# A change to a kernel

A Trainium2 kernel in Tile. Each change is traced through the code before it is run; then its result is given, and at the end why.

## The inputs

From the reference program:

~~~python
D_MODEL = 1024
BATCH = 1
SEQ = 512
DEPTH = 1
HEAD_DIM = 64
BLOCK = 128
EPS = 1e-6
NEG_INF = -1e30
SWA_Q_HEADS = 8
SWA_KV_HEADS = 2
SWA_WINDOW = 128
DIL_PATTERNS = ((128, 1), (512, 4), (2048, 16))
N_DIL = 3
DIL_HEADS = 4
SSM_GROUP = 16
SSM_GROUPS = 32
SSM_WIDTH = SSM_GROUP * SSM_GROUPS
SSM_STATE = 64
DT_MIN = 1e-3
DT_MAX = 1e-1
N_BRANCH = 3
FFN_DIM = 2816
CONV_WIDTH = 3
A_Q = SWA_Q_HEADS * HEAD_DIM
A_KV = SWA_KV_HEADS * HEAD_DIM
B_Q = N_DIL * DIL_HEADS * HEAD_DIM
B_KV = DIL_HEADS * HEAD_DIM
GATE_W = N_BRANCH * D_MODEL
IN_SPLITS = (A_Q, A_KV, A_KV, B_Q, B_KV, B_KV, SSM_WIDTH, GATE_W)
IN_WIDTH = A_Q + 2 * A_KV + B_Q + 2 * B_KV + SSM_WIDTH + GATE_W
kernel_name = "hybrid_swa_dilated_s5_gated_block"
~~~

The reference program's inputs, by name, type and shape:

~~~text
x: float32 [1, 512, 1024]
norm_mix: float32 [1, 1024]
w_in: float32 [1, 1024, 5632]
attn_sinks: float32 [1, 8]
ssm_lambda_re: float32 [1, 32, 64]
ssm_lambda_im: float32 [1, 32, 64]
ssm_log_dt: float32 [1, 32]
ssm_b_re: float32 [1, 32, 64, 16]
ssm_b_im: float32 [1, 32, 64, 16]
ssm_c_re: float32 [1, 32, 16, 64]
ssm_c_im: float32 [1, 32, 16, 64]
ssm_d: float32 [1, 512]
w_glu: float32 [1, 512, 512]
b_glu: float32 [1, 512]
w_branch_a: float32 [1, 512, 1024]
w_branch_b: float32 [1, 256, 1024]
w_branch_c: float32 [1, 512, 1024]
w_out: float32 [1, 1024, 1024]
norm_ffn: float32 [1, 1024]
w_up: float32 [1, 1024, 5632]
conv_w: float32 [1, 3, 5632]
conv_b: float32 [1, 5632]
w_down: float32 [1, 2816, 1024]
norm_final: float32 [1024]
~~~

## The kernel

This version passes the check below. Parts that the changes do not touch are left out, as marked.

~~~python
import math
from contextlib import ExitStack
import concourse.bass as bass
import concourse.tile as tile
from concourse import mybir
from concourse._compat import with_exitstack
from concourse.masks import make_identity
F32 = mybir.dt.float32
F32R = mybir.dt.float32r
I32 = mybir.dt.int32
AF = mybir.ActivationFunctionType
# ... lines 12 to 18 stand in the diff
NT = T // 128
FF = 2816
NF = FF // 128
EPS = 1e-6
NEG = -1e30
SCALE = 0.125
C_QA, C_KA, C_VA, C_QD, C_KD, C_VD, C_U, C_G = 0, 512, 640, 768, 1536, 1792, 2048, 2560
@with_exitstack
def hybrid_block(
    ctx: ExitStack,
    tc: tile.TileContext,
    x, norm_mix, w_in, attn_sinks, lam_re, lam_im, log_dt, b_re, b_im, c_re, c_im, d_skip,
    w_glu, b_glu, w_branch_a, w_branch_b, w_branch_c, w_out, norm_ffn, w_up, conv_w, conv_b,
    w_down, norm_final, out,
):
    nc = tc.nc
    V, S, G, PE, SY = nc.vector, nc.scalar, nc.gpsimd, nc.tensor, nc.sync
    ctx.enter_context(tc.manual_schedule())
    const = ctx.enter_context(tc.tile_pool(name="const", bufs=1))
    st = ctx.enter_context(tc.tile_pool(name="st", bufs=4))
    hp_ = ctx.enter_context(tc.tile_pool(name="hT", bufs=1))
    yp = ctx.enter_context(tc.tile_pool(name="y8k", bufs=3))
    sl = ctx.enter_context(tc.tile_pool(name="sl", bufs=46))
    dr = ctx.enter_context(tc.tile_pool(name="dr", bufs=2, space=bass.MemoryType.DRAM))
    psp = ctx.enter_context(tc.tile_pool(name="psp", bufs=2, space=bass.MemoryType.PSUM))
    PSB = {"mm": 2, "sc": 2, "pt": 2, "o": 2}
    def slot(shape, dt=F32, name="s"):
        return sl.tile(shape, dt, tag="s", name=name)
    def y8(shape, dt=F32, name="y"):
        return yp.tile(shape, dt, tag="y8", name=name)
    def bank(tag, shape=(128, 512), name=None):
        return psp.tile(list(shape), F32, tag=tag, bufs=PSB[tag], name=name or tag)
    def cst(shape, name, dt=F32):
        return const.tile(shape, dt, name=name)
    def copy_act(o, i, scale=None):
        if scale is None:
            S.activation(o, i, AF.Copy)
        else:
            S.activation(o, i, AF.Copy, scale=scale)
    class Chunk:
        def __init__(self, loads, pieces):
            self.loads, self.defs, self.p = loads, pieces, {}
            self.own = pieces[0][2] is not None
        def load(self):
            self.raw = st.tile([128, 2048], F32, tag="raw", bufs=2, name="raw")
            for dst, src in self.loads:
                SY.dma_start(dst(self.raw), src)
        def split(self, i, hi_eng=None, lo_eng=None):
            shape, pairs, mk = self.defs[i]
            hi, lo = (mk or piece)(shape, "whi"), (mk or piece)(shape, "wlo")
            for view, src in pairs:
                r = src(self.raw)
                if hi_eng is None:
                    copy_act(view(hi), r)
                else:
                    hi_eng.tensor_copy(view(hi), r)
                (lo_eng or V).tensor_tensor(view(lo), r, view(hi).bitcast(F32), op=ALU.subtract)
            self.p[i] = (hi, lo)
    def piece(shape, tag):
        return st.tile(shape, F32R, tag=tag, name=tag)
    def full(t):
        return t
    def cols(w, c0, nl=1):
# ... lines 82 to 89 left out
        c.get = lambda k, a: tuple(t[:, k % 4, a * 128:a * 128 + 128] for t in c.p[k // 4])
        return c
    def qcols(w, cc):
        def v(r):
            return r[:, :].rearrange("p (k g n) -> p k g n", g=2, n=128)
        def src(r, i, j):
            return v(r)[:, 4 * i:4 * i + 4].rearrange("p k g (j d) -> p k j g d", j=2)[:, :, j, :, :]
        loads = []
        for g in range(2):
            c0 = C_QA + g * 256 + cc * 128
            loads.append((lambda r, g=g: v(r)[:, :, g, :],
                          w.rearrange("(k p) n -> p k n", p=128)[:, :, c0:c0 + 128]))
        c = Chunk(loads, [([128, 4, 2, 2, 64],
                           [(lambda t, j=j: t[:, :, j, :, :], lambda r, i=i, j=j: src(r, i, j)) for j in range(2)],
                           None) for i in range(2)])
        c.get = lambda k, a: tuple(t[:, k % 4, a, :, :].rearrange("p g d -> p (g d)") for t in c.p[k // 4])
        return c
    def rows(nk, n, loads):
        pc = 1024 // nk
        def v(r):
            return r[:, :].rearrange("p (k n) -> p k n", n=n)
        c = Chunk([(lambda r, d=d: d(v(r)), s) for d, s in loads],
                  [([128, nk, pc], [(lambda t: t[:, :, :], lambda r, i=i: v(r)[:, :, i * pc:(i + 1) * pc])], None)
                   for i in range(n // pc)])
        def get(k, a):
            o = a * 128 % pc
            return tuple(t[:, k, o:o + 128] for t in c.p[a * 128 // pc])
        c.get = get
        return c
    def krows(w, k0, nk, c0, mk=None):
        def v(r):
            return r[:, 0:nk * 512].rearrange("p (k n) -> p k n", n=512)
        c = Chunk([(v, w.rearrange("(k p) n -> p k n", p=128)[:, k0:k0 + nk, c0:c0 + 512])],
                  [([128, 2, 512], [(lambda t: t[:, :, :], lambda r, i=i: v(r)[:, 2 * i:2 * i + 2, :])], None)
                   for i in range(nk // 2)] if mk is None else
                  [([128, 1, 512], [(lambda t: t[:, :, :], lambda r, i=i: v(r)[:, i:i + 1, :])], mk)
                   for i in range(nk)])
# ... lines 127 to 132 stand in the diff
        PE.matmul(ps, wh, xl, start=False, stop=False)
        PE.matmul(ps, wl, xh, start=False, stop=last)
    def mm3m(ps, xh, xl, w, first, last):
        wh, wl = w
        PE.matmul(ps, xh, wh, start=first, stop=False)
        PE.matmul(ps, xh, wl, start=False, stop=False)
        PE.matmul(ps, xl, wh, start=False, stop=last)
    def tile_mm(ps, w, c, nk, act, o=slice(0, T)):
        for k in range(nk):
            xh, xl = act(k)
            mm3(ps[:, o], w.get(k, c), xh[:, o], xl[:, o], k == 0, k == nk - 1)
    units = []
    early = {}
    later = []
    plan = {}
    def add(chunk, fn):
        units.append((chunk, fn))
        return len(units) - 1
    def before(u, *fns):
        plan.setdefault(u, []).extend(fns)
    def run(first, live):
        order, start, last = [], [], {}
        for u, (c, _) in enumerate(units):
            if id(c) not in last:
                order.append(c)
                start.append(u)
            last[id(c)] = u
        state = {"loaded": 1, "live": live}
        done = [0] * len(order)
# ... lines 162 to 167 stand in the diff
            if ci >= len(order):
                return
            c = order[ci]
            while done[ci] < min(n, len(c.defs)):
                if not c.own:
                    if state["live"] == 4:
                        return
                    state["live"] += 1
# ... lines 176 to 182 stand in the diff
            ci = order.index(c)
            cur = max(cur, ci)
            split_to(ci, 99)
            assert done[ci] == len(c.defs)
            fs = plan.get(u, []) + later
            later.clear()
            if u in AUX_FIRST:
                for f in fs:
                    f()
                fs = []
            if cur + 1 < len(order):
                left = len(order[cur + 1].defs) - done[cur + 1]
                split_to(cur + 1, done[cur + 1] - (-left // (start[cur + 1] - u)))
            for c2, n in early.get(u, []):
                split_to(order.index(c2), n)
            for f in fs:
                f()
            fn()
            if last[id(c)] == u and not c.own:
                state["live"] -= len(c.defs)
    queue = []
    deferring = [False]
    def emit(fn):
        if deferring[0]:
            queue.append(fn)
        else:
            fn()
    def pump(n):
        for _ in range(min(n, len(queue))):
            queue.pop(0)()
    def ts(o, i, s1, op0, s2=None, op1=None):
        if op1 is None:
            emit(lambda: V.tensor_scalar(o, i, s1, None, op0=op0))
        else:
            emit(lambda: V.tensor_scalar(o, i, s1, s2, op0=op0, op1=op1))
        return o
    def stt(o, a, s, b, op0, op1):
        emit(lambda: V.scalar_tensor_tensor(o, a, s, b, op0=op0, op1=op1))
        return o
    def tt(o, a, b, op, eng=None):
        emit(lambda: (eng or V).tensor_tensor(o, a, b, op=op))
        return o
    mhalf, epsv = cst([128, 1], "mhalf"), cst([128, 1], "epsv")
    V.memset(mhalf, -0.5)
    V.memset(epsv, EPS)
    warm = cst([128, 1], "warm")
    S.activation(warm, mhalf, AF.Tanh)
    ident = cst([128, 128], "ident")
    make_identity(nc, ident)
    xa = [y8([128, 2, DM], name=f"x{i}") for i in range(2)]
    def load_x(t):
        SY.dma_start(xa[t // 2][:, t % 2, :], x[0, t * 128:(t + 1) * 128, :])
# ... lines 235 to 255 left out
    for tl, src in zip(braw, (b_re, b_im)):
        SY.dma_start(tl, src.rearrange("o (q g) p h -> (o g p) q h", g=2))
    craw = [slot([128, 4, 2, 64], name="craw") for _ in range(2)]
    for tl, src in zip(craw, (c_re, c_im)):
# ... lines 260 to 263 left out
    hT = [hp_.tile([128, KD, T], F32R, tag=n, name=n) for n in ("hTh", "hTl")]
# ... lines 265 to 267 left out
        G.tensor_tensor(dst, dst, mhalf.to_broadcast(list(dst.shape)), op=ALU.pow)
    def to_hT(pair, xs, gcol, dst, tags, hook=lambda: None):
        for kk in range(KD // 2):
# ... lines 271 to 285 left out
    def square1(t):
        junk = st.tile([128, DM], F32, tag="whi", name="junk")
# ... lines 288 to 290 left out
    def scale1(t):
        xv, rs = xa[t // 2][:, t % 2, :], stat[:, 4 + t:5 + t]
# ... lines 293 to 309 left out
        for kind, ks in ((0, range(KD)), (2, range(kh)), (1, range(KD)), (2, range(kh, KD))):
# ... lines 311 to 347 left out
    MUL, ADD, SUB = ALU.mult, ALU.add, ALU.subtract
# ... lines 349 to 454 left out
        for _ in range(6):
# ... lines 456 to 472 left out
        W.append(y8([128, 2, 4, 16, 16], name="W"))
        wt.extend(slot([128, 2, 16, 16], name="wt") for _ in range(2))
        cmul([W[0][:, i, 3] for i in range(2)], [b[:, :, :] for b in braw], [bc(fr), bc(fi)],
             [t[:, i] for t in wt for i in range(2)])
        for tau in (2, 1, 0):
# ... lines 478 to 490 left out
        DI.append(slot([128, 16, 32], name="DI"))
# ... lines 492 to 496 left out
    def ssm_cpow():
        Vw.append(y8([128, 2, 4, 16, 16], name="Vw"))
        vt = [slot([128, 2, 16, 16], name="vt") for _ in range(2)]
        prev = V0
        for k in range(4):
            nxt = [Vw[0][:, i, k] for i in range(2)]
# ... lines 503 to 507 left out
    def expand(dst, src, j, scale=None):
# ... lines 509 to 511 left out
    def ssm_bd(j):
        for i in range(2):
            expand(BDs[j % 2][i], W[0][:, i], j)
        US[j] = slot([128, 4, 128], name="us")
        for tau in range(4):
            V.tensor_copy(US[j][32 * tau:32 * tau + 32],
                          uT[0][32 * j:32 * j + 32].rearrange("p t (c a) -> p t c a", a=4)[:, :, :, tau])
    def ssm_inj(j):
        bd = BDs[j % 2]
        INJ[j] = [slot([128, 4, 128], name="inj") for _ in range(2)]
        for i in range(2):
            pb = bank("pt")
            for t in range(4):
                PE.transpose(pb[:, t * 128:(t + 1) * 128],
                             bd[i][:, t].rearrange("p k g h -> p (k g h)"), ident)
            copy_act(INJ[j][i][:, :, :], pb[:, :].rearrange("p (t c) -> p t c", t=4))
        pk = bank("o", (128, 4, 32))
        for t in range(4):
            for i in range(2):
                PE.matmul(pk[:, t, :], bd[i][:, t].rearrange("p k g h -> p (k g h)"),
                          V0b[i][:, 4 * t + j].rearrange("p g h -> p (g h)"), start=(i == 0), stop=(i == 1))
        tz = TZ[j]
        for ti in range(4):
            for to in range(ti + 1, 4):
                b = 3 - (to - ti)
                copy_act(tz[32 * ti:32 * ti + 32, :, to, :], pk[32 * b:32 * b + 32, :, :])
        for ti in range(4):
            tt(tz[32 * ti:32 * ti + 32, :, ti, :], pk[96:128, :, :],
               DI[0][96:128].rearrange("p (t j) c -> p t j c", j=4)[:, :, j, :], ADD)
    def ssm_ob(j):
        for i in range(2):
            expand(OB[j][i], Vw[0][:, i], j, None if i == 0 else -1.0)
    yS = []
    Es, Xs, A4s = {}, {}, {}
    def ssm_e(j):
        def v(tab):
            return tab.rearrange("p (t j) b -> p t j b", j=4)[:, :, j, :]
        b = [v(t)[:, :, None, :].to_broadcast([128, 4, 8, 16]) for t in eb]
        a = [v(t)[:, :, :, None].to_broadcast([128, 4, 8, 16]) for t in ea]
        E = [slot([128, 4, 8, 16], name="E") for _ in range(2)]
        t0 = slot([128, 4, 8, 16], name="et")
        tt(E[0], b[0], a[0], MUL, G)
        tt(t0, b[1], a[1], MUL, G)
        tt(E[0], E[0], t0, SUB, G)
        tt(E[1], b[0], a[1], MUL, G)
        tt(t0, b[1], a[0], MUL, G)
        tt(E[1], E[1], t0, ADD, G)
        Es[j] = [e[:, :, :, :].rearrange("p t a b -> p (t a b)") for e in E]
        A4s[j] = slot([128, 4, 128], name="a4")
        V.tensor_copy(A4s[j], mag4.rearrange("p (t j) -> p t j", j=4)[:, :, j:j + 1].to_broadcast([128, 4, 128]))
        V.memset(A4s[j][:, :, 0:1], 0.0)
    def ssm_m1(j):
        Er, Ei = Es.pop(j)
        s = []
        inj = INJ.pop(j)
        for i in range(2):
            pb = bank("sc", (128, 4, 128))
            for t in range(4):
                PE.matmul(pb[:, t, :], inj[i][:, t, :], US[j][:, t, :], start=True, stop=True)
            s.append(pb[:, :, :].rearrange("p t c -> p (t c)"))
        a, b, zr, zi = (slot([128, 512], name="z")[:, :] for _ in range(4))
        tt(zr, s[0], Er, MUL)
        tt(a, s[1], Ei, MUL)
        tt(zi, s[1], Er, MUL)
        tt(b, s[0], Ei, MUL)
        tt(zr, zr, a, ADD, G)
        tt(zi, zi, b, SUB, G)
        a4 = A4s.pop(j)[:, :, :].rearrange("p t c -> p (t c)")
        V.tensor_tensor_scan(a, a4, zr, 0.0, op0=MUL, op1=ADD)
        V.tensor_tensor_scan(b, a4, zi, 0.0, op0=MUL, op1=ADD)
        yield
        X = [slot([128, 4, 128], name="X") for _ in range(2)]
        x3 = slot([128, 512], name="xt")[:, :]
        def sh(v):
            return v.rearrange("p (t c) -> p t c", c=128)[:, :, 0:127]
        for i in range(2):
            G.memset(X[i][:, :, 0:1], 0.0)
        tt(zr, a, Er, MUL)
        tt(x3, b, Ei, MUL)
        tt(X[0][:, :, 1:128], sh(zr), sh(x3), SUB, G)
        tt(zi, a, Ei, MUL)
        tt(b, b, Er, MUL)
        tt(X[1][:, :, 1:128], sh(zi), sh(b), ADD, G)
        Xs[j] = X
        yield
    def ssm_m2(j):
        if not yS:
            yS.append(y8([128, 4, T], name="yS"))
        X, tz, us, ob = Xs.pop(j), TZ.pop(j), US.pop(j), OB.pop(j)
        py = bank("o", (128, 4, 128))
        for t in range(4):
            PE.matmul(py[:, t, :], tz[:, t].rearrange("p a b -> p (a b)"), us[:, t, :], start=True, stop=False)
            for i in range(2):
                PE.matmul(py[:, t, :], ob[i][:, t].rearrange("p k g h -> p (k g h)"), X[i][:, t, :],
# ... lines 606 to 612 stand in the diff
        for b in range(4):
            PE.transpose(pb[:, b * 128:(b + 1) * 128], v[:, b, :], ident)
        o = slot([128, 4, 128], name=name)
        copy_act(o, pb[:, :].rearrange("p (b c) -> p b c", b=4))
        return o
    proj = {}
    def proj_unit(chunk, a, key):
        def fn():
            ps = bank("mm")
            tile_mm(ps, chunk, a, KD, h_act)
            proj[key] = slot([128, T], name="pj")
            copy_act(proj[key], ps)
        return add(chunk, fn)
    ya = []
    VA = []
    def attn_a(i):
        nk = 1 if i == 0 else 2
        k0 = 0 if i == 0 else (i - 1) * 128
        mx, nm, l, es = (cst([128, 8], f"{n}{i}") for n in ("mxA", "nmA", "lA", "esA"))
        kA = proj["kA"]
        P = {}
        for jp in range(2):
            pb = [bank("sc", (128, 2, 256)) for _ in range(2)]
            for a in range(2):
                for g in range(2):
                    p = slice(64 * g, 64 * g + 64)
                    PE.matmul(pb[g][:, a, 0:nk * 128], proj["qA", 2 * jp + a][p, i * 128:i * 128 + 128],
                              kA[p, k0:k0 + nk * 128], start=True, stop=True)
            for g in range(2):
                sm = slot([128, 2, 256], name="smA")
                for a in range(2):
                    h = g * 4 + 2 * jp + a
                    P[h] = sm[:, a, 0:nk * 128]
                    V.tensor_tensor_reduce(out=P[h], in0=pb[g][:, a, 0:nk * 128],
                                           in1=maskA[:, 256 - nk * 128:256], scale=1.0, scalar=-3e38,
                                           op0=ADD, op1=ALU.max, accum_out=mx[:, h:h + 1])
            if jp == 0:
                yield
        stt(nm, mx, -SCALE, nsink, MUL, ALU.min)
        tt(es, sink, nm, ADD)
        S.activation(es, es, AF.Exp)
        for h in range(8):
            S.activation(P[h], P[h], AF.Exp, bias=nm[:, h:h + 1], scale=SCALE, accum_out=l[:, h:h + 1])
        tt(l, l, es, ADD)
        V.reciprocal(l, l)
        for h in range(8):
            ts(P[h], P[h], l[:, h:h + 1], MUL)
        yield
        if not ya:
            ya.extend(y8([128, 4, T], F32R, name=f"ya{n}") for n in range(2))
        po = bank("o")
        for kb in range(nk):
# ... lines 665 to 686 left out
        S.activation(a, y, AF.Square, scale=math.sqrt(0.044715))
        stt(a, a, 1.0, y, ADD, MUL)
        yield
        S.activation(a, a, AF.Tanh, scale=GC)
# ... lines 691 to 696 left out
    def glu_unit(chunk, t):
        def fn():
            if not yc:
                yc.extend(y8([128, 4, T], F32R, name=f"yc{i}") for i in range(2))
            ps = bank("mm")
# ... lines 702 to 709 left out
    VB = {}
    def r4(v):
        return v.rearrange("p (i r) -> p r i", r=4)
    def attn_b(hp):
# ... lines 714 to 716 left out
        for ip in range(2):
            pb = [bank("sc", (128, 2, 256)) for _ in range(2)]
            for a in range(2):
                i = 2 * ip + a
                nk, k0 = (1, 0) if i == 0 else (2, (i - 1) * 128)
# ... lines 722 to 725 left out
            for e in range(2):
                sm = slot([128, 2, 256], name="smB0")
                for a in range(2):
                    i = 2 * ip + a
                    nk = 1 if i == 0 else 2
# ... lines 731 to 754 left out
        for g in (1, 2):
# ... lines 756 to 769 left out
            for e in range(2):
                for r in range(4):
                    v = P12[g, e][:, r, :]
                    S.activation(v, v, AF.Exp, bias=nm[:, g, r, e:e + 1], scale=SCALE,
                                 accum_out=l[:, g, r, e:e + 1])
# ... lines 775 to 823 left out
        for kb in range(2):
            pTs = []
            first = 1 if kb == 0 else 0
# ... lines 827 to 846 left out
    def gate_unit(chunk, a, b, d):
        def fn():
            ps = bank("mm")
# ... lines 850 to 860 left out
    def branch_unit(chunk, a, nk, act, b, d):
        def fn():
            ps = bank("mm" if b == 0 or d % 4 < 2 else "o", name="mm")
# ... lines 864 to 878 left out
        copy_act(mh[d], m[d], scale=0.5)
        stt(ml[d], m[d], 0.5, mh[d][:, :].bitcast(F32), MUL, SUB)
    def branch_units(nk, loads, act, b):
        n = 2048 // nk
        us_ = []
        for c in range(DM // n):
            ch = rows(nk, n, loads(c * n, n))
# ... lines 886 to 888 left out
    x1 = []
    acc = {}
    ssq, fss = cst([128, 16], "ssq"), cst([128, 16], "fss")
# ... lines 892 to 895 left out
    def residual(t, half, ps, sq):
        o = slice(half * 512, half * 512 + 512)
        v = x1[t // 2][:, t % 2, o]
        tt(v, v, ps, ADD)
        S.activation(ps, v, AF.Square, accum_out=sq[:, half * 4 + t:half * 4 + t + 1])
# ... lines 901 to 905 left out
    def out_unit(chunk, pair, half, ci, last):
        def fn():
            if not x1:
                x1.extend(y8([128, 2, DM], name=f"x1{i}") for i in range(2))
                for t in range(NT):
                    SY.dma_start(x1[t // 2][:, t % 2, :], x[0, t * 128:(t + 1) * 128, :])
            toks = (2 * pair, 2 * pair + 1)
            first = ci == (0 if half == 0 else 0)
            order = [(t, k) for k in range(4) for t in toks]
            if first:
                for t in toks:
                    acc[t] = bank(("sc", "o") [half] if pair == 0 else ("sc", "mm")[half], name="acc")
            if ci == 1:
                order = [(t, k) for t in toks for k in range(4)]
            for t, k in order:
                kk = ci * 4 + k
                o = slice(t * 128, t * 128 + 128)
                mm3m(acc[t], mh[kk][:, o], ml[kk][:, o], chunk.get(k), kk == 0, kk == KD - 1)
                if kk == KD - 1:
                    residual(t, half, acc[t], ssq)
                    if last:
                        r = rms(t, ssq)
                        xs[t] = [slot([128, 512], name="xs") for _ in range(2)]
                        for hf in range(2):
                            ts(xs[t][hf], x1[t // 2][:, t % 2, hf * 512:hf * 512 + 512], r, MUL)
        return fn
    def norm2(pair, tags):
        if not h2:
            h2.extend(hp_.tile([128, KD, T], F32R, tag=n, name=n + "2") for n in ("hTh", "hTl"))
        to_hT(pair, [lambda k, x_=xs[2 * pair + i]: x_[k // 4][:, k % 4 * 128:k % 4 * 128 + 128] for i in range(2)],
              vcol2[:, 0:8], h2, tags)
    cpar = cst([128, 4, NF * 2], "cpar")
    cws = []
    def conv_load():
        for i in range(2):
            cws.append(slot([88, 128], name="cw"))
            for a in range(2):
                k = 2 * i + a
                src = conv_w[0, k] if k < 3 else conv_b[0]
                SY.dma_start(cws[i][44 * a:44 * a + 44, :], src.rearrange("(k p) -> k p", p=128))
    def conv_params():
        for i in range(2):
            pb = bank("pt")
            PE.transpose(pb[:, 0:88], cws[i], ident[0:88, 0:88])
            V.tensor_copy(cpar[:, 2 * i:2 * i + 2, :].rearrange("p a k -> p (a k)"), pb[:, 0:88])
    def conv(dst, ps, f):
# ... lines 952 to 958 stand in the diff
        if not cc:
            cc.append(y8([128, 4, T], name="cc"))
        f = 2 * c + a
        g, v = cc[0][:, a, :], cc[0][:, 2 + a, :]
        if not val:
            conv(g, ps, f)
            later.append(lambda: S.activation(g, g, AF.Silu))
            return
# ... lines 967 to 976 stand in the diff
                fps[c, a, val] = bank(tag, name="up")
            tile_mm(fps[c, a, val], chunk, a, KD, h2_act, o)
# ... lines 979 to 1059 stand in the diff
        for t in OB[j]:
            V.memset(t, 0.0)
        S.activation(TZ[j][:, :, :, :].rearrange("p a b c -> p (a b c)"), epsv.to_broadcast([128, 512]), AF.Copy,
                     scale=0.0)
    wup = bank("o", name="wup")
    for i in range(NWARM):
        PE.transpose(wup[:, 0:128], ident, ident)
    masks_pool()
    for i in range(2):
        V0b.append(slot([128, 16, 2, 16], name="V0b"))
        G.memset(V0b[i], 0.0)
    for j in range(2):
        BDs.append([slot([128, 4, 4, 2, 16], name="bd") for _ in range(2)])
        for i in range(2):
            G.memset(BDs[j][i], 0.0)
    pv = bank("o")
# ... lines 1076 to 1083 left out
    cu[0].split(0, V, G)
    cu[0].split(1, V, G)
# ... lines 1086 to 1094 left out
    cu[1].split(0, V, G)
    cu[1].split(1, V, G)
# ... lines 1097 to 1104 left out
    add(cu[1], lambda: u_second(1))
    for c in range(2):
        ch = qcols(w_in[0], c)
        for a in range(2):
            proj_unit(ch, a, ("qA", 2 * c + a))
    ch = cols(w_in[0], C_KA)
    proj_unit(ch, 0, "kA")
    proj_unit(ch, 1, "vA")
    for c, ch in enumerate(gate_chunks(0)):
        for a in range(2):
            gate_unit(ch, a, 0, 2 * c + a)
    for c0, key in ((C_KD, lambda a: ("kB", a)), (C_QD, lambda a: ("qB", 0, a)), (C_VD, lambda a: ("vB", a)),
                    (C_QD + 256, lambda a: ("qB", 1, a)), (C_QD + 512, lambda a: ("qB", 2, a))):
        ch = cols(w_in[0], c0)
        for a in range(2):
            proj_unit(ch, a, key(a))
# ... lines 1121 to 1124 left out
    for c, ch in enumerate(gate_chunks(1)):
        for a in range(2):
            gate_unit(ch, a, 1, 2 * c + a)
    gc = gate_chunks(2)
    for c, ch in enumerate(gc[:2]):
        for a in range(2):
            gate_unit(ch, a, 2, 2 * c + a)
    ch = rows(4, 512, [(lambda r: r, w_glu[0].rearrange("(k p) n -> p k n", p=128))])
    for t in range(4):
        glu_unit(ch, t)
    wb = w_branch_b[0].rearrange("(k p) n -> p k n", p=128)
    branch_units(2, lambda c0, n: [(lambda r: r, wb[:, :, c0:c0 + n])], lambda k: (yb[k][0], yb[k][1]), 1)
    for c, ch in enumerate(gc[2:]):
        for a in range(2):
            gate_unit(ch, a, 2, 4 + 2 * c + a)
# ... lines 1140 to 1143 left out
    mk = lambda shape, tag: slot(shape, F32R, name="wo")
    ko = [krows(w_out[0], 4 * (i % 2), 4, 512 * (i // 2), mk if i < 2 else None) for i in range(4)]
    for pair, half, last in ((0, 0, False), (0, 1, True), (1, 1, False), (1, 0, True)):
        for ci in range(2):
            add(ko[2 * half + ci], out_unit(ko[2 * half + ci], pair, half, ci, last))
    for u, i, n in ((63, 0, 1), (64, 0, 2), (65, 0, 3), (66, 0, 4), (66, 1, 1), (67, 1, 2), (68, 1, 3), (69, 1, 4),
                    (69, 2, 1), (70, 2, 2), (71, 3, 1), (72, 3, 2)):
        early.setdefault(u, []).append((ko[i], n))
    u_up = len(units)
    for c in range(NF // 2):
        cg, cv = cols(w_up[0], c * 256), cols(w_up[0], FF + c * 256)
        for o in ((P0_, P1_) if c == 0 else (slice(0, T),)):
            for val, ch in enumerate((cg, cv)):
# ... lines 1157 to 1168 stand in the diff
    A = [attn_a(i) for i in range(4)]
    B = [attn_b(i) for i in range(2)]
    M = [ssm_m1(j) for j in range(4)]
    before(0, lambda: pump(99), ssm_b, lambda: pump(6), ssm_phase)
    before(1, lambda: pump(9))
    before(2, lambda: pump(9))
# ... lines 1175 to 1195 stand in the diff
    before(24, lambda: ssm_m2(3))
    for u, h in ((25, 0), (26, 0), (28, 0), (30, 0), (31, 1), (32, 1), (33, 0), (34, 1), (35, 0), (36, 0), (36, 1),
                 (37, 0), (38, 0), (39, 1), (41, 1), (42, 1), (43, 1), (44, 1)):
        before(u, st_(B[h]))
    for t in range(4):
        g = gelu(t)
        for i in range(3):
            before(37 + t + i, st_(g))
    before(27, conv_load)
    before(30, conv_params)
# ... lines 1206 to 1212 stand in the diff
        'w_out', 'norm_ffn', 'w_up', 'conv_w', 'conv_b', 'w_down', 'norm_final']
_OUTS = [((1, 512, 1024), 'float32')]
def kernel(**inputs):
    import numpy as _np
    import concourse.bacc as _bacc
    import concourse.tile as _tile
    from concourse import mybir as _mybir
    from concourse.bass_utils import run_bass_kernel_spmd as _run
    nc = _bacc.Bacc("TRN2", target_bir_lowering=False, num_devices=1)
    arrays, args = {}, []
    for name in _INS:
        a = _np.ascontiguousarray(inputs[name])
        arrays[f"in_{name}_dram"] = a
        args.append(nc.dram_tensor(f"in_{name}_dram", a.shape, _mybir.dt.from_np(a.dtype), kind="ExternalInput").ap())
    for i, (shape, dtype) in enumerate(_OUTS):
        dt = _mybir.dt.from_np(_np.dtype(dtype))
        args.append(nc.dram_tensor(f"out_{i}_dram", shape, dt, kind="ExternalOutput").ap())
# ... lines 1230 to 1233 left out
~~~

## The check

Each version is built for the chip and then run in the instruction-level simulator with its race detector on. The run must end, and the outputs must be finite and agree with the reference within bounds. A version can fail by a data race, a semaphore race, a deadlock, NaN or inf, wrong values, a read of memory that it has not written, or a refusal by the build. The simulator fills memory that was never written with NaN and refuses most reads of bytes that still belong to an earlier tile. Tile gives a tile its slot at its first write; tiles of one tag take their slots in the order in which the code first writes them, while other ready work may be reordered; a deadlock over slots is found when the kernel is built.

## Change 1, to the kernel above

~~~diff
--- before.py
+++ after.py
@@ -12,7 +12,7 @@
 ALU = mybir.AluOpType
 AX = mybir.AxisListType
 NWARM = 32
-AUX_FIRST = (7, 11, 15, 19, 33, 35)
+AUX_FIRST = (7, 8, 10, 11, 14, 15, 18, 19, 20, 33, 35)
 T = 512
 DM = 1024
 KD = DM // 128
@@ -127,6 +127,26 @@
         n = 2 if mk is None else 1
         c.get = lambda k: tuple(t[:, k % n, :] for t in c.p[k // n])
         return c
+    class Sum:
+        def __init__(self, k0, nk, col, row):
+            self.k0, self.nk, self.col, self.row = k0, nk, col, row
+            self.src = w_down[0].rearrange("(k h p) n -> p k h n", h=2, p=128)
+            self.defs, self.p, self.own, self.plus = [1], {}, False, None
+        def block(self, col, row):
+            return self.src[:, self.k0:self.k0 + self.nk, row, col * 512:col * 512 + 512]
+        def load(self):
+            self.raw = raw_tile(self.nk)
+            SY.dma_start(self.raw, self.block(self.col, self.row))
+        def split(self, i, hi_eng=None, lo_eng=None):
+            r = self.raw
+            if self.plus is not None:
+                V.tensor_tensor(r, r, self.plus.raw, op=ADD)
+            hi, lo = (piece([128, 2, 512], n)[:, 0:self.nk, :] for n in ("whi", "wlo"))
+            copy_act(hi, r)
+            V.tensor_tensor(lo, r, hi.bitcast(F32), op=SUB)
+            self.p[0] = (hi, lo)
+        def get(self, k):
+            return tuple(t[:, k, :] for t in self.p[0])
     def mm3(ps, w, xh, xl, first, last):
         wh, wl = w
         PE.matmul(ps, wh, xh, start=first, stop=False)
@@ -162,6 +182,8 @@
         done[0] = len(first.defs)
         def load_to(n):
             while state["loaded"] < min(n, len(order)):
+                if isinstance(order[state["loaded"]], Sum) and rn[0] >= 4 and not RB:
+                    return
                 order[state["loaded"]].load()
                 state["loaded"] += 1
         def split_to(ci, n):
@@ -176,7 +198,7 @@
                 c.split(done[ci], None, G if c.own and done[ci] % 2 else V)
                 done[ci] += 1
             if done[ci] == len(c.defs):
-                load_to(ci + 3)
+                load_to(ci + (6 if isinstance(c, Sum) else 3))
         load_to(3)
         cur = -1
         for u, (c, fn) in enumerate(units):
@@ -606,7 +628,10 @@
                           start=False, stop=(i == 1))
         for tau in range(4):
             o = yS[0][32 * j:32 * j + 32].rearrange("p t (c a) -> p t c a", a=4)[:, :, :, tau]
-            copy_act(o, py[32 * tau:32 * tau + 32])
+            if tau % 2:
+                V.tensor_copy(o, py[32 * tau:32 * tau + 32])
+            else:
+                copy_act(o, py[32 * tau:32 * tau + 32])
     def to_nat(src, name, strided=False):
         pb = bank("pt")
         v = src[:, :].rearrange("p (i r) -> p r i", r=4) if strided else src[:, :].rearrange("p (b i) -> p b i", b=4)
@@ -952,7 +977,7 @@
         S.activation(dst, ps, AF.Identity, bias=cpar[:, 3, f:f + 1], scale=cpar[:, 2, f:f + 1])
         stt(dst[:, 1:T], ps[:, 0:T - 1], cpar[:, 1, f:f + 1], dst[:, 1:T], MUL, ADD)
         stt(dst[:, 2:T], ps[:, 0:T - 2], cpar[:, 0, f:f + 1], dst[:, 2:T], MUL, ADD)
-    gh, gl, cc = {}, {}, []
+    cc = []
     fps = {}
     def up_use(c, a, val):
         ps = fps.pop((c, a, val))
@@ -967,10 +992,56 @@
         conv(v, ps, NF + f)
         def product():
             tt(v, v, g, MUL)
-            gh[f], gl[f] = slot([128, T], F32R, name="gh"), slot([128, T], F32R, name="gl")
-            copy_act(gh[f], v)
-            later.append(lambda: tt(gl[f], v, gh[f][:, :].bitcast(F32), SUB))
+            if a:
+                later.append(lambda: sums(c))
         later.append(product)
+    NP, FULL = NF // 2, 5
+    H, R = {}, {}
+    Q0, Q1 = slice(0, 256), slice(256, 512)
+    other = {}
+    def store(dt=F32R):
+        if other.get(dt):
+            return other[dt].pop(0)
+        return slot([128, T], dt, name="op")[:, :]
+    def parts(key, src, view=lambda t: t):
+        h, l = store(), store()
+        copy_act(view(h), src)
+        tt(view(l), src, view(h).bitcast(F32), SUB)
+        H[key] = (h, l)
+    def sums(c):
+        if c == NP - 2:
+            for dt in (F32, F32R):
+                y = y8([128, 4, T], dt, name="ops")
+                other[dt] = [y[:, j, :] for j in range(4)]
+        if c % 2 == 0:
+            R[c, 4] = slot([128, T], name="op")[:, :] if c < NP - 1 else RS[0]
+        v = cc[0][:, 2:4, :]
+        a11, a12, a21, a22 = (v[:, j, t * 256:t * 256 + 256] for t in range(2) for j in range(2))
+        s5 = s6 = a21
+        tt(R[c - c % 2, 4][:, Q1 if c % 2 else Q0], a11, a21, SUB)
+        tt(s5, a21, a22, SUB)
+        parts((c, 1), v[:, 0, :])
+        tt(s6, s5, a11, SUB)
+        two = lambda t: t.rearrange("p (j n) -> p j n", j=2)
+        if c < FULL:
+            parts((c, 2), v[:, :, Q1], two)
+        else:
+            R[c, 2] = store(F32)
+            copy_act(two(R[c, 2]), v[:, :, Q1])
+        R[c, 3] = store(F32)
+        copy_act(R[c, 3][:, Q0], a12)
+        tt(R[c, 3][:, Q1], a12, s6, ADD)
+    def late(c, i):
+        o = Q0 if (c, i) == (NP - 1, 4) else slice(0, T)
+        parts((c, i), R.pop((c, i))[:, o], lambda t: t[:, o])
+    TOK = {"p1": (1, 0), "p5": (1, 1), "p6": (2, 0), "p4": (2, 1), "p2": (3, 0), "p3": (3, 1)}
+    def tok(c, kind):
+        if kind == "p7":
+            key, j = (c - c % 2, 4), c % 2
+        else:
+            i, j = TOK[kind]
+            key = (c, i)
+        return tuple(t[:, j * 256:j * 256 + 256] for t in H[key])
     def up_unit(chunk, c, a, val, o, tag):
         def fn():
             if o.start == 0:
@@ -979,81 +1050,88 @@
             if o.stop == T:
                 up_use(c, a, val)
         return fn
-    gfin = []
-    def load_gfin():
-        gfin.append(hp_.tile([128, DM], F32, tag="hTh", name="gfin"))
+    gfin, x2, RS, RB, RW, rn = [], [], [], [], [], [0]
+    xd = dr.tile([T, DM], F32, tag="xd", bufs=1, name="xd")
+    def park():
+        for t in range(NT):
+            SY.dma_start(xd[t * 128:(t + 1) * 128, :], x1[t // 2][:, t % 2, :])
+    def down_begin():
+        x2.append(hp_.tile([128, NT, DM], F32, tag="hTh", name="x2"))
+        big = hp_.tile([128, 4, DM], F32, tag="hTl", name="big")
+        gfin.append(big[:, 0, :])
+        RS.append(big[:, 1, 0:512])
+        RB.extend(big[:, j, :] for j in (2, 3))
+    def down_loads():
+        SY.dma_start(x2[0], xd[:, :].rearrange("(t p) n -> p t n", p=128))
         SY.dma_start(gfin[0], norm_final[None, :].to_broadcast([128, DM]))
-    DTAG = (("sc", "sc", "pt", "pt"), ("mm", "mm", "o", "o"))
-    def down_unit(chunk, half, k0, n):
+    def raw_tile(nk):
+        j = rn[0] % 6
+        rn[0] += 1
+        if j < 4 and len(RW) <= j // 2:
+            RW.append(st.tile([128, 2048], F32, tag="raw", bufs=2, name="raw"))
+        t = RW[j // 2][:, j % 2 * 1024:j % 2 * 1024 + 1024] if j < 4 else RB[j - 4]
+        return t.rearrange("p (k n) -> p k n", n=512)[:, 0:nk, :]
+    PS = {}
+    BANK = {"p1": "sc", "p5": "pt", "p6": "mm", "p4": "o", "p2": "sc", "p7": "mm", "p3": "o"}
+    def xv(t, half):
+        return x2[0][:, t, half * 512:half * 512 + 512]
+    def add_to(t, half, ps, op=ADD):
+        tt(xv(t, half), xv(t, half), ps, op)
+    def square(t, half, junk):
+        S.activation(junk, xv(t, half), AF.Square, accum_out=fss[:, 2 * t + half:2 * t + half + 1])
+    def down_unit(chunk, kind, k0, n, first, last):
         def fn():
-            if k0 == 0:
-                for t in range(NT):
-                    acc[t] = bank(DTAG[half][t], name="acc")
-            order = [(t, k) for k in range(n) for t in range(NT)]
-            whole = slice(0, 512)
-            if k0 + n == NF:
-                order = [(t, k) for t in range(NT) for k in range(n)]
-                if half == 1:
-                    order = order[:-n]
-            order = [(t, k, whole) for t, k in order]
-            final = k0 + n == NF and half == 1
-            if final:
-                order += [(NT - 1, k, c) for c in (slice(0, 256), slice(256, 512)) for k in range(n)]
-                fin = {0: bank("sc", name="fin"), 256: bank("pt", name="fin")}
-            for t, k, c in order:
-                o = slice(t * 128, t * 128 + 128)
-                kk = k0 + k
-                w = tuple(v[:, c] for v in chunk.get(k))
-                if final and t == NT - 1:
-                    ps, starts, stops = fin[c.start][:, 0:256], k == 0, k == n - 1
-                else:
-                    ps = acc[t]
-                    starts, stops = kk == 0, kk == (NF - 5 if half == 1 and t == NT - 1 else NF - 1)
-                mm3m(ps, gh[kk][:, o], gl[kk][:, o], w, starts, stops)
-                if not stops:
-                    continue
-                if kk < NF - 1:
-                    y = x1[t // 2][:, t % 2, 512:1024]
-                    tt(y, y, ps, ADD)
-                    continue
-                if half == 0:
-                    residual(t, half, acc[t], fss)
-                    row = x1[t // 2][:, t % 2, whole]
-                    stt(fss[:, 8 + t:9 + t], fss[:, t:t + 1], 1.0 / DM, epsv, MUL, ADD)
-                    tt(row, row, gfin[0][:, whole], MUL, G)
-                    continue
-                y, oc = x1[t // 2][:, t % 2, 512 + c.start:512 + c.stop], cc[0][:, t, c]
-                ss = fss[:, 4 + t:5 + t] if c.start == 0 else fss[:, 12:13]
-                tt(y, y, ps, ADD)
-                S.activation(ps, y, AF.Square, accum_out=ss)
-                for f in rest[:1] if final and t == NT - 1 else rest[:]:
-                    rest.remove(f)
-                    f()
-                tt(oc, y, gfin[0][:, 512 + c.start:512 + c.stop], MUL, G if t < NT - 2 else V)
-                parts.append(ss)
-                if c.stop == 512:
-                    for ss in parts:
-                        ms = fss[:, 8 + t:9 + t]
-                        stt(ms, ss, 1.0 / DM, ms, MUL, ADD)
-                    parts.clear()
-                    finish(t)
+            for t in range(2):
+                if first:
+                    PS[kind, t] = bank(BANK[kind], name=kind)
+                for k in range(n):
+                    xh, xl = (v[:, t * 128:t * 128 + 128] for v in tok(k0 + k, kind))
+                    mm3m(PS[kind, t], xh, xl, chunk.get(k), first and k == 0,
+                         last and k == n - 1)
+                if last:
+                    ends(kind, t)
         return fn
-    parts, rest = [], []
+    def ends(kind, t):
+        ps = PS[kind, t]
+        if kind == "p1":
+            es[t] = slot([128, 512], name="e")
+            copy_act(es[t], ps)
+            add_to(t, 0, ps)
+        elif kind == "p6":
+            tt(es[t], es[t], ps, ADD)
+        elif kind == "p4":
+            e, p5 = es[t], PS["p5", t]
+            add_to(2 + t, 0, e)
+            add_to(2 + t, 0, ps)
+            tt(e, p5, e, SUB)
+            later.append(lambda: (add_to(t, 1, e), add_to(2 + t, 1, e)))
+        elif kind == "p2":
+            add_to(t, 0, ps)
+            square(t, 0, ps)
+            part(t, 0)
+        elif kind == "p7":
+            add_to(2 + t, 0, ps)
+            add_to(2 + t, 1, ps, SUB)
+            square(2 + t, 0, ps)
+            square(2 + t, 1, ps)
+            part(2 + t, 0)
+            finish(2 + t)
+        elif kind == "p3":
+            add_to(t, 1, ps)
+            square(t, 1, ps)
+            finish(t)
+    es = {}
+    def part(t, half):
+        ms, ss = fss[:, 8 + t:9 + t], fss[:, 2 * t + half:2 * t + half + 1]
+        stt(ms, ss, 1.0 / DM, epsv if half == 0 else ms, MUL, ADD)
     def finish(t):
-        ms, row, y = fss[:, 8 + t:9 + t], x1[t // 2][:, t % 2, 0:512], cc[0][:, t, :]
+        ms = fss[:, 8 + t:9 + t]
+        part(t, 1)
         G.tensor_tensor(ms, ms, mhalf, op=ALU.pow)
-        def first():
-            copy_act(row, row, scale=ms)
-            SY.dma_start(out[0, t * 128:(t + 1) * 128, 0:512], row)
-        def second():
-            ts(y, y, ms, MUL)
-            SY.dma_start(out[0, t * 128:(t + 1) * 128, 512:1024], y)
-        rest.extend((first, second))
-        if t == NT - 1:
-            first()
-            second()
-        elif t < NT - 2:
-            rest.pop(0)()
+        for half in range(2):
+            o = slice(half * 512, half * 512 + 512)
+            stt(xv(t, half), xv(t, half), ms, gfin[0][:, o], MUL, MUL)
+            SY.dma_start(out[0, t * 128:(t + 1) * 128, o], xv(t, half))
     for j in range(4):
         OB[j] = [slot([128, 4, 4, 2, 16], name="ob") for _ in range(2)]
         TZ[j] = slot([128, 4, 4, 32], name="tz")
@@ -1157,12 +1235,32 @@
                 for a in range(2):
                     add(ch, up_unit(ch, c, a, val, o, ("mm", "o")[val]))
     u_down = len(units)
-    for half in range(2):
-        k0 = 0
-        for n in (2, 4, 4, 4, 4, 4):
-            ch = krows(w_down[0], k0, n, half * 512)
-            add(ch, down_unit(ch, half, k0, n))
-            k0 += n
+    SWEEPS = ((("p1", 0, 0, None), ("p5", 1, 0, "p1"), ("p6", 1, 1, "p5"), ("p4", 0, 1, "p6")),
+              (("p2", 0, 1, None), ("p7", 1, 0, "p3"), ("p3", 1, 1, None)))
+    GROUPS = [(c, min(2, NP - c)) for c in range(0, NP, 2)]
+    sums_ = []
+    for i, sweep in enumerate(SWEEPS):
+        gs = GROUPS if i == 0 else GROUPS[-1:] + GROUPS[:-1]
+        for j, (k0, n) in enumerate(gs):
+            group = {kind: Sum(k0, n, col, row) for kind, col, row, _ in sweep}
+            for kind, col, row, plus in sweep:
+                ch = group[kind]
+                ch.plus = group.get(plus)
+                u = add(ch, down_unit(ch, kind, k0, n, j == 0, j == len(gs) - 1))
+                sums_.append((u, ch))
+                if kind == sweep[1][0]:
+                    nxt = gs[j + 1] if j + 1 < len(gs) else (NP - 1, 1) if i == 0 else None
+                    if nxt and (i == 1 or j + 1 == len(gs)):
+                        fs = [(c, 3) for c in range(nxt[0], nxt[0] + nxt[1])] + [(nxt[0], 4)]
+                    else:
+                        fs = [(c, 2) for c in range(nxt[0], nxt[0] + nxt[1]) if c >= FULL] if nxt else []
+                    for d, (c, o) in enumerate(fs):
+                        before(u + min(d, len(sweep) - 2), lambda c=c, o=o: late(c, o))
+    for i, (u, ch) in enumerate(sums_):
+        for d in (2, 3):
+            if i + d < len(sums_):
+                early.setdefault(u, []).append((sums_[i + d][1], 1))
+    early.setdefault(u_down - 1, []).append((sums_[1][1], 1))
     def st_(g):
         return lambda: next(g)
     CP = ssm_cpow()
@@ -1175,21 +1273,22 @@
     before(3, lambda: ssm_bd(0))
     before(4, lambda: ssm_inj(0), lambda: ssm_bd(1), lambda: ssm_e(0), st_(CP))
     before(5, lambda: ssm_inj(1), lambda: ssm_bd(2))
-    before(6, lambda: ssm_inj(2), lambda: ssm_bd(3), st_(CP), st_(A[0]))
-    before(7, st_(A[0]), lambda: ssm_inj(3))
-    before(8, lambda: VA.append(to_nat(proj["vA"], "VA")), lambda: ssm_ob(0), lambda: ssm_ob(1))
-    before(9, st_(A[0]), st_(M[0]), lambda: ssm_ob(2))
-    before(10, lambda: ssm_ob(3), st_(A[0]), st_(M[0]), st_(A[1]))
-    before(11, st_(A[1]))
+    before(6, lambda: ssm_inj(2), lambda: ssm_bd(3), st_(CP))
+    M = [ssm_m1(j) for j in range(4)]
+    before(7, lambda: ssm_inj(3), st_(A[0]))
+    before(8, lambda: VA.append(to_nat(proj["vA"], "VA")), lambda: ssm_ob(0), st_(A[0]))
+    before(9, st_(M[0]), lambda: ssm_ob(1))
+    before(10, st_(A[0]), st_(M[0]), lambda: ssm_ob(2), st_(A[1]))
+    before(11, st_(A[0]), lambda: ssm_ob(3), st_(A[1]))
     before(12, lambda: ssm_m2(0), lambda: ssm_e(1))
     before(13, st_(A[1]), st_(M[1]))
     before(14, st_(A[1]), st_(M[1]), st_(A[2]))
-    before(15, st_(A[1]), st_(A[2]))
-    before(16, lambda: ssm_m2(1), lambda: ssm_e(2))
+    before(15, st_(A[1]), lambda: ssm_m2(1), st_(A[2]))
+    before(16, lambda: ssm_e(2))
     before(17, st_(A[2]), st_(M[2]))
     before(18, st_(A[2]), st_(M[2]), st_(A[3]))
-    before(19, st_(A[2]), st_(A[3]))
-    before(20, lambda: ssm_m2(2), lambda: VB.setdefault(0, [to_nat(proj["vB", 0], "VB0")]), lambda: ssm_e(3))
+    before(19, st_(A[2]), lambda: ssm_m2(2), st_(A[3]))
+    before(20, lambda: VB.setdefault(0, [to_nat(proj["vB", 0], "VB0")]), lambda: ssm_e(3))
     before(21, st_(A[3]), st_(M[3]), lambda: VB[0].append(to_nat(proj["vB", 0], "VB1", True)))
     before(22, st_(A[3]), st_(M[3]), lambda: VB.setdefault(1, [to_nat(proj["vB", 1], "VB0")]))
     before(23, st_(A[3]), lambda: VB[1].append(to_nat(proj["vB", 1], "VB1", True)))
@@ -1206,7 +1305,9 @@
     before(u_out + 2, lambda: S.activation(warm, mhalf, AF.Silu))
     before(u_out + 5, lambda: norm2(0, ("pt", "o", "pt", "o")))
     before(u_up + 2, lambda: norm2(1, ("pt", "sc", "pt", "sc")))
-    before(u_down + 1, load_gfin)
+    before(u_up + 3, park)
+    before(u_down, down_begin)
+    before(u_down + 2, down_loads)
     run(cu[1], 2)
 _INS = ['x', 'norm_mix', 'w_in', 'attn_sinks', 'ssm_lambda_re', 'ssm_lambda_im', 'ssm_log_dt', 'ssm_b_re',
         'ssm_b_im', 'ssm_c_re', 'ssm_c_im', 'ssm_d', 'w_glu', 'b_glu', 'w_branch_a', 'w_branch_b', 'w_branch_c',
~~~

### Trace

**Step 1, the hunks.**
- AUX_FIRST gains 8, 10, 14, 18, 20: their extra work is issued before the weight splits.
- `Sum`: w_down blocks, optionally added to another block's raw, split into tags whi/wlo.
- `load_to`/`split_to`: a stop until `RB` exists, and a lookahead of 6.
- `ssm_m2`: odd tau copies move to Vector.
- `product`, `sums`, `parts`, `late`, `tok`: new operand storage in tag s and tag y8.
- `park`, `down_begin`, `down_loads`, `raw_tile`: DRAM tile xd, tags hTh, hTl, raw.
- `down_unit`, `ends`, `finish`: seven products in banks sc, pt, mm, o.
- Schedule: two sweeps, `late` and `early` entries, moved A, M, ob and m2 steps.

**Step 2, is the algebra right?** `a11, a12, a21, a22` iterate t outside and j inside, so a12 is token half 0 with odd row block, matching f = 2c + a and `"(k h p) n -> p k h n"`.
With the in-place lines: R4 = A11−A21 is taken first, then s5 = A21−A22, `parts((c,1))` stores [A11 | s5], then s6 = s5−A11, then [s6 | A22] and [A12 | A12+s6].
Weights: p1 B11, p5 B11+B12, p6 B11+B12+B22, p4 all four, p2 B21, p7 B12+B22, p3 B22.
C12 = p5−p1−p6+p3 = A11·B12 + A12·B22.
C21 = p1+p6+p4+p7: the A11 terms cancel, A21 keeps B11, A22 keeps B21.
C22 = p5−p1−p6−p7 = A21·B12 + A22·B22.
`ends` makes exactly these sums, with `add_to(2 + t, 1, ps, SUB)` for the last. The identity holds, and each read of a21 comes before its overwrite.

**Step 3, can cc be overwritten before `sums` reads it?** Units of c are g0, g1, v0, v1. The v1 product runs at g0 of c+1 and appends `sums(c)`, which runs at g1 of c+1. The next write of `cc[0][:, 2]` is v0 of c+1, one unit later. For c=10, `sums(10)` runs at u_down+1, and `RS` is filled by `down_begin` at u_down. Ordered at both ends.

**Step 4, slots of tag s.** For c=0..8: (c,1) takes 18, (c,2) for c<5 takes 10, R2 for c=5..8 takes 4, R3 takes 9, R4 takes 5. The total is 46, equal to `bufs=46`. For c=9 and 10, F32R stores are four and F32 stores are four, matching the two `ops` tiles of four; R[10,4] is in RS.
Does another slot stay live then? In the old code gh and gl took 44. Of the older tiles that printed lines read after `norm2(1)` at u_up+2, such as cpar, h2 and x1, none is in tag s; xs end at norm2. So 46 fits.
First further demand is `late(5,2)` at p5 of group (2,2), needing 2; group (0,2) has by then released eight. `es` takes two in group 10. Later demands come after further releases. No cycle.

**Step 5, y8.** Three slots: x1 twice and cc. `ops` is first written in `sums(9)`. x1 is last read by `park` at u_up+3, and no down unit names x1 any more. Both x1 slots return once the DMA into xd has finished, which the release waits for. xd is a tracked pool tile, written by park and read whole in `down_loads`: (t p) matches the row blocks.

**Step 6, the raw ring.** When cg10 is split, Sum0 loads into RW[0], the slot cg10 has finished with. When cv10 is split, Sum1 loads the other half. At u_down−2 the left-count gives Sum0 its split, and `load_to(ci + 6)` loads Sum2 (RW[1], cv10's slot) and Sum3. Sum4 stops at `rn[0] >= 4 and not RB`.
At u_down−1 Sum1 splits; at u_down Sum2 and Sum3 split, then down_begin sets RB. At u_down+1 `split_to` of a finished Sum calls load_to again, so loading restarts with Sum4 and Sum5 in RB.
In the middle: splitting Sum i loads up to i+5, whose buffer is that of i−1. The last reader of i−1 is the split of i, through `plus`. For p7, `plus` is p3, number i+1, already loaded and not yet altered. That closes the reversed order.

**Step 7, live pieces.** At u_down−1: cv10 holds two, Sum0 and Sum1 one each, four in all. At u_down cv10 is gone and Sum0..3 make four. Each unit then frees one and splits i+3. The assert on the current unit therefore finds its split already done.

**Step 8, tags hTh and hTl.** x2 is [128,4,1024] fp32, 16 KiB, as is h2; big likewise. Their first writes wait for h2, whose last matmuls are in u_down−1. `down_loads` at u_down+2 precedes the first `xv` use, at p1 of group 10. gfin is loaded there too, before `finish`.

**Step 9, `late`.** Group (8,2) of sweep 0 prepares (10,2); group 10 prepares (10,3) and (10,4); sweep 1 starts with 10. Each next pair gets (c,3), (c+1,3), (c,4) at p7 and p3, before its p2. For c=10 only Q0 of key 4 is written and `tok` takes j = 0. No unwritten half is read.

**Step 10, PSUM and operands.** p1 and p2 share sc, p6 and p7 mm, p4 and p3 o, each with two buffers; the first tenant's readers are issued before the second's first matmul, the p5 bank is read in p4's `ends`. Groups open together sit in different banks, so one start does not clear another's bits, which the Trainium skill's PSUM page says it does over a whole bank. `tt(e, p5, e, SUB)` has one PSUM input. Vector and Scalar reading py share a bank, an actual collision if unordered; Tile serialises same-bank pairs of two engines.

**Step 11, norm.** Squares use columns 0..7, ms uses 8..11. Tokens 2,3 square both halves after p7; the deferred C12 and C22 adds run at the unit after p4, before that. `finish` adds half 1, takes pow, then scales.

**Step 12, early schedule.** A[0] still has four steps (7, 8, 10, 11), VA is appended at 8 before its second step. A[1..3] keep five steps each. M[0] ends at 10 before m2(0) at 12; M[1] ends at 14 before m2(1) at 15; M[2] ends at 18 before m2(2) at 19. ob(3) at 11 precedes all its use. The second `M` merely gives fresh generators. A[0] now overlaps M[0]'s second step, holding its four P slots longer; the total at unit 10 rests on lines left out and cannot be formed.

**Step 13, weighing.** No fault was found. The riskiest access is the raw ring under `plus`, closed by the i+5 lookahead; next is the exact 46 slots, closed by the `other` tiles. The residual risk is the early slot peak. The forecast is a pass.

Verdict before the run: it passes the check (chance of passing: 80 in 100).

### Result

The version passed the check. It also gave the right result on a Trainium2 chip.

## Why change 1 passed

A near version read memory that it had not written, or went out of bounds:

~~~text
RuntimeError: Attempt to read data for sbuf tensor big_5989 (id: 699) accessed memory that's potentially conflicting with
  - hTl2_4073 (line 956, id: 528)
~~~

From that version to this one (the hunks that bear on the fault; 4 others are left out):

~~~diff
--- before.py
+++ after.py
@@ -1030,5 +1033,6 @@
         tt(R[c, 3][:, Q1], a12, s6, ADD)
     def late(c, i):
-        parts((c, i), R.pop((c, i)))
+        o = Q0 if (c, i) == (NP - 1, 4) else slice(0, T)
+        parts((c, i), R.pop((c, i))[:, o], lambda t: t[:, o])
     TOK = {"p1": (1, 0), "p5": (1, 1), "p6": (2, 0), "p4": (2, 1), "p2": (3, 0), "p3": (3, 1)}
     def tok(c, kind):
~~~

The easiest place to break is `late(10, 4)`. `NP` is 11, so tile pair c=10 has no odd partner. `sums(10)` puts the A11−A21 operand in `RS[0]` by `tt(R[c - c % 2, 4][:, Q1 if c % 2 else Q0], ...)`. With c even, only columns 0:256 are written; no `sums(11)` ever fills 256:512.

`RS[0]` is `big[:, 1, 0:512]`, and `big` takes the slot of tag `hTl`, which `h2`'s low half held before. So columns 256:512 still carry that older tile.

The near version's `late` ran `parts((c, i), R.pop((c, i)))`, a copy of all 512 columns. That ties to its message: a read of `big` that conflicts with `hTl2`. The message does not name the reading instruction; among the printed differing lines only this read's range in `big` changes.

Here `o = Q0 if (c, i) == (NP - 1, 4) else slice(0, T)` narrows source and destination to the written half. `tok` then takes j = c − (c − c % 2) = 0 for c=10, so the unwritten half of `H[10, 4]` is never read either.

The rule, from the check's text and the message: most reads of bytes that still belong to an earlier tile are refused, the near version's among them. Even in the near version no matmul would have used those columns.

The trace in hindsight. The forecast was right. Step 9 decided it: "For c=10 only Q0 of key 4 is written and `tok` takes j = 0" is the real protection, though step 13 ranked the raw ring and the 46 slots above it.

Step 12 is false in "holding its four P slots longer": A[0]'s first-to-last span was units 6 to 10 and is now 7 to 11, equally long. The overlap itself is new: at unit 10 the old lines ran A[0]'s last step just before M[0]'s second, and that last step now comes at unit 11.

Step 10 is false in "an actual collision if unordered". `py[32 * tau:32 * tau + 32]` gives each copy its own 32-partition quadrant, and the Trainium skill's PSUM page says that two engines on different quadrants of one bank do not collide.

The 46 slots (18+10+4+9+5), the algebra and the raw-ring order recount correctly. The pass settles the early slot peak that step 12 left open on left-out lines.

To carry over. When work is paired into shared tiles and the count is odd, check the last, unpaired item: unless the other half is filled first, every later copy of its tile must be limited to the half that was written, above all where the tile reuses an older tile's slot.
